# A change to a kernel

A Trainium2 kernel in Tile. Each change is traced through the code before it is run; then its result is given, and at the end why.

## The inputs

From the reference program:

~~~python
D_MODEL = 1024
BATCH = 1
SEQ = 512
DEPTH = 2
N_MIXERS = 4
DN_ALPHA = (2.0 * DEPTH) ** 0.25
DN_BETA = (8.0 * DEPTH) ** -0.25
LN_EPS = 1e-5
GDN_HEADS = 8
GDN_DK = D_MODEL // GDN_HEADS
GDN_DV = D_MODEL // GDN_HEADS
GDN_CONV = 4
GDN_CHUNK = 64
RET_HEADS = 4
RET_DK = D_MODEL // RET_HEADS
RET_DV = 2 * D_MODEL // RET_HEADS
RET_CHUNK = 128
RET_ROPE_BASE = 10000.0
GMLP_CHUNK = 128
GMLP_WIDTH = 2 * D_MODEL
GMLP_GROUPS = 8
SB_HEADS = 16
SB_DH = D_MODEL // SB_HEADS
SB_BLOCK = 128
FFN_HIDDEN = ((8 * D_MODEL // 3 + 255) // 256) * 256
FFN_CONV = 3
F32 = jnp.float32
DEPTH_2 = 1
HG_HEADS = 4
HG_HD = 128
HG_WIDTH = HG_HEADS * HG_HD
HG_CHUNK = 64
NSA_HEADS = 8
NSA_KV_HEADS = 2
NSA_HD = 64
NSA_GROUP = NSA_HEADS // NSA_KV_HEADS
NSA_WIDTH = NSA_HEADS * NSA_HD
NSA_KV_WIDTH = NSA_KV_HEADS * NSA_HD
N_BRANCH = 3
CMP_BLOCK = 32
CMP_STRIDE = 16
CMP_HIDDEN = 256
SLC_BLOCK = 64
SLC_TOPK = 16
SLC_Q_CHUNK = 64
WIN = 512
WIN_Q_BLOCK = 128
ROPE_DIM = NSA_HD // 4
def setup_inputs(seed=0):
    out = dict(first_inputs(seed))
    for name, value in second_inputs(seed + 1).items():
        if name != "x":
            out[name + "_2"] = value
    return out
def setup_inputs(seed=0):
    import zlib
    import numpy as np
    out = dict(_drawn_inputs(seed))
    spreads = {}
    factors = {'cond_b': 8.0,
     'ada_b': 4.429,
     'ffn_conv_b': 8.0,
     'gdn_norm_w': 8.0,
     'norm1_g_2': 6.833,
     'hg_norm_g_2': 22.073,
     'q_norm_g_2': 93.804,
     'k_norm_g_2': 30.593,
     'pe_cmp_2': 200.0,
     'norm2_g_2': 20.198,
     'conv_b_2': 20.775}
    for name, (base, spread) in spreads.items():
        noise = np.random.default_rng([zlib.crc32(name.encode()), seed]).standard_normal(out[name].shape)
        drawn = base * np.exp(spread * noise) if base else spread * noise
        out[name] = __import__('jax').numpy.asarray(drawn.astype(out[name].dtype))
    for name, factor in factors.items():
        out[name] = (out[name] * factor).astype(out[name].dtype)
    return out
~~~

## The kernel

This version passes the check below. Parts that the changes do not touch are left out, as marked.

~~~python
import math
from contextlib import ExitStack
from itertools import chain
import numpy as np
import concourse.bass as bass
import concourse.tile as tile
from concourse import mybir
from concourse._compat import with_exitstack
import concourse._compat as _compat
def _warn_once_fixed(msg, *args, **kwargs):
    kwargs.pop("level", None)
_compat.warn_once_per_call_stack = _warn_once_fixed
# ... lines 13 to 22 left out
OP = mybir.AluOpType
# ... lines 24 to 26 left out
T = 512
# ... lines 28 to 104 left out
def kernel_body(ctx: ExitStack, tc: tile.TileContext, a, out: bass.AP, stop=99):
# ... lines 106 to 120 left out
    V, A, G, PE = [Engine(e) for e in (nc.vector, nc.scalar, nc.gpsimd, nc.tensor)]
    def nosync(later, earlier):
        tc.add_manual_dep(later.ins, earlier.ins.name,
                          mybir.DependencyInfo(mybir.DependencyClass.NoSync, mybir.DependencyReason.DATA), reason="order")
    cpool = ctx.enter_context(tc.tile_pool(name="cpool", bufs=1))
    wpool = ctx.enter_context(tc.tile_pool(name="wpool", bufs=1))
    apool = ctx.enter_context(tc.tile_pool(name="apool", bufs=1))
    tpool = ctx.enter_context(tc.tile_pool(name="tpool", bufs=1))
    psum = ctx.enter_context(tc.tile_pool(name="psum", bufs=1, space=PSUM))
# ... lines 130 to 132 left out
    def act(o, i, func, **kw):
        name = SETS.get(func)
        if name is None:
            return A.activation(o, i, func, **kw)
        if table[0] != name:
            load = A.preload_act_table_set(name)
            for u in table[2]:
                nosync(load, u)
            table[:3] = [name, load, []]
        r = A.activation(o, i, func, **kw)
        nosync(r, table[1])
        table[2].append(r)
        return r
    UK = 2
# ... lines 147 to 160 left out
        return psum.tile([P, T], F32, name=name, tag="mm", bufs=4)
    def psp(name="ps"):
        return psum.tile([P, T], F32, name=name, tag="ps", bufs=4)
# ... lines 164 to 187 left out
        maskr[mi] = cpool.tile([P, P], F32R, name="maskr%d" % mi)
        V.tensor_copy(maskr[mi], mk)
    ones = cpool.tile([P, P], F32, name="ones")
    V.memset(ones, 1.0)
    zero1 = cpool.tile([P, 1], F32, name="zero1")
    V.memset(zero1, 0.0)
    keep = cpool.tile([P, T], F32, name="keep")
    V.memset(keep, 1.0)
    V.memset(keep[:, 0:T:P], 0.0)
    def ccol(v, name):
        t_ = cpool.tile([P, 1], F32, name=name)
        V.memset(t_, v)
        return t_
    eps_l = ccol(1e-5 / (ALPHA * ALPHA), "eps_l")
    eps_r = ccol(1e-6, "eps_r")
    for half, src in ((0, vec), (1, vecb)):
        pv = psp("pv")
        for k in range(3):
            PE.transpose(pv[:, k * P:(k + 1) * P], src[:, k * P:(k + 1) * P], ident)
        V.tensor_copy(vecT[:, half * 384:half * 384 + 384], pv[:, :384])
    def col(name, k=0, n=1):
        o = VOFF[name] + k
        return vecT[:, o:o + n]
    ahead = {}
    def wload(src, k0, nk, c0):
        raw = wpool.tile([P, UK, 256], F32, name="wr", tag="wr", bufs=4)[:, :nk]
        SP.dma_start(raw, rows(src[k0 * P:(k0 + nk) * P, c0:c0 + 256]))
        return raw
    def wunit(src, k0, nk, c0):
        raw = ahead.pop((k0, c0)) if (k0, c0) in ahead else wload(src, k0, nk, c0)
        tick()
        return split_unit(raw, nk, 256)
    def split_unit(raw, nk, n):
        hi = wpool.tile([P, UK, 256], F32R, name="wh", tag="wh", bufs=3)[:, :nk, :n]
        lo = wpool.tile([P, UK, 256], F32R, name="wl", tag="wl", bufs=3)[:, :nk, :n]
        act(hi, raw, AF.Copy)
        V.tensor_sub(lo, raw, hi)
        return hi, lo
    def mm3(ps, w, h, first, last):
        PE.matmul(ps, w[0], h[0], start=first, stop=False)
        PE.matmul(ps, w[0], h[1], start=False, stop=False)
        pace[1] = PE.matmul(ps, w[1], h[0], start=False, stop=last)
    def skew(jobs):
        for t in range(max(len(j) + u for u, j in enumerate(jobs))):
            for u in range(len(jobs)):
                if 0 <= t - u < len(jobs[u]):
                    jobs[u][t - u]()
            yield
# ... lines 236 to 241 stand in the diff
        kt = len(hs) if feed is None else 8
        def products(k, cells):
            h = hs[k]
            if gn or not late_low:
                for ps, hi, lo in cells:
                    mm3(ps, (hi, lo), h, k == 0, k == kt - 1)
                return
            for ps, hi, lo in cells:
                PE.matmul(ps, hi, h[0], start=k == 0, stop=False)
                PE.matmul(ps, lo, h[0], start=False, stop=False)
            for ps, hi, lo in cells:
                pace[1] = PE.matmul(ps, hi, h[1], start=False, stop=k == kt - 1)
        for gn, grp in enumerate(groups):
            pss = []
            for g in grp:
                pss.append([(mmp if len(pss) < 2 else psp)() for _ in range(2)])
            held = []
            for k0 in range(0, kt, UK):
                nk = min(UK, kt - k0)
                if len(hs) <= k0:
                    feed(k0)
                us = [wunit(src, k0, nk, g[0]) for g in grp]
                if split_last and gn == len(groups) - 1 and k0 >= kt - 2 * UK:
                    held += [(k0 + k, us[0][0][:, k], us[0][1][:, k]) for k in range(nk)]
                    continue
# ... lines 267 to 272 stand in the diff
                    for k, hi, lo in held:
                        products(k, [(pss[0][n], hi[:, n * P:n * P + P], lo[:, n * P:n * P + P])])
                    for f in evac(grp[0][1] * 2 + n, pss[0][n]) or []:
                        f()
                yield
                continue
            for _ in skew([evac(g[1] * 2 + n, pss[gi][n]) or [] for gi, g in enumerate(grp) for n in range(2)]):
                pass
    def dense_tm(hs, src, c0, evac):
        kt = len(hs)
        ps = [psum.tile([P, T], F32, name="mmt", tag="mm", bufs=4)[:, :256] for _ in range(4)]
        for k0 in range(0, kt, UK):
            hi, lo = wunit(src, k0, UK, c0)
            for k in range(k0, k0 + UK):
                for i in range(4):
                    ts = slice(i * P, (i + 1) * P)
                    hh, hl = hs[k][0][:, ts], hs[k][1][:, ts]
                    PE.matmul(ps[i], hh, hi[:, k - k0], start=k == 0, stop=False)
                    PE.matmul(ps[i], hh, lo[:, k - k0], start=False, stop=False)
                    pace[1] = PE.matmul(ps[i], hl, hi[:, k - k0], start=False, stop=k == kt - 1)
        for i in range(4):
            evac(i, ps[i])
    def split(src, pool=None, names=("hh", "hl")):
        pool = pool or (at, at)
        hi, lo = pool[0](F32R, names[0]), pool[1](F32R, names[1])
        act(hi, src, AF.Copy)
        V.tensor_sub(lo, src, hi)
        return hi, lo
    def affine_split(src, ca, cb, first=False):
        hi, lo = at(F32R, "hh"), at(F32R, "hl")
        f = tt("hf")
        a_, v_ = (f, hi) if first else (hi, f)
        V.tensor_scalar(v_, src, ca, cb, op0=OP.mult, op1=OP.add)
        act(a_, src, AF.Identity, bias=cb, scale=ca)
        table[3] = V.tensor_sub(lo, f, hi)
        return hi, lo
    def rsqrt_newton(dst, y0, v, eps, tmp):
        V.scalar_tensor_tensor(tmp, y0, -0.5, y0, op0=OP.mult, op1=OP.mult)
        V.scalar_tensor_tensor(tmp, v, eps, tmp, op0=OP.add, op1=OP.mult)
        V.scalar_tensor_tensor(dst, tmp, 1.5, y0, op0=OP.add, op1=OP.mult)
    X = cpool.tile([P, 8, T], F32, name="X")
    ecol = cpool.tile([P, 8], F32, name="ecol")
    e2col = cpool.tile([P, 8], F32, name="e2col")
    act(e2col, col("c_2", 0, 8), AF.Silu)
    mod = [cpool.tile([P, 48], F32, name=f"mod{l}") for l in range(3)]
    def rows_to_cols(ps, nblk, dst, bias, nq=4):
        sb = tt("rowsb")
        act(sb[:, :nblk * P], ps[:, :nblk * P], AF.Copy)
        pt = psp("pt")
        for b in range(nblk):
            PE.transpose(pt[:, b * P:(b + 1) * P], sb[:, b * P:(b + 1) * P], ident)
        V.tensor_tensor(dst.rearrange("p (q b) -> p b q", b=nblk),
                        pt[:, :nblk * P].rearrange("p (b r) -> p b r", b=nblk)[:, :, 0:P:P // nq],
                        bias.rearrange("p (q b) -> p b q", b=nblk), op=OP.add)
    pc = psp("pc")
# ... lines 328 to 355 left out
    for i in range(4):
        for hf in range(2):
            xt_ = at(name="xin")
            SP.dma_start(xt_, a["x"][0, i * P:(i + 1) * P, hf * T:(hf + 1) * T])
            xin.append(xt_)
# ... lines 361 to 365 left out
    def first_mod(b):
        pa = psp("pa")
        acc = aws[b, 0]
        if b:
            nosync(V.tensor_scalar(acc, acc, ecol[:, 0:1], None, op0=OP.mult), table[3])
            for k in range(1, 8):
                V.scalar_tensor_tensor(acc, aws[b, k], ecol[:, k:k + 1], acc, op0=OP.mult, op1=OP.add)
        for k in range(1 if b else 8):
            for u in range(2):
                PE.matmul(pa[64 * u:64 * u + 64, :256],
                          ones[:, :64] if b else ecol[:, k:k + 1].to_broadcast([P, 64]),
# ... lines 377 to 379 left out
        act(sb[:, :256], pa[:, :256], AF.Copy)
        pt = psp("pt")
# ... lines 382 to 385 left out
        V.tensor_tensor(m3, pt[:, :256].rearrange("p (j r) -> p j r", j=2)[:, :, 0:P:64], b3_, op=OP.add)
# ... lines 387 to 392 left out
    def ada_jobs(w, e, m, bname, vecs):
        for v in vecs:
            for n in (2 * v, 2 * v + 1):
                acc = []
                for k0 in range(0, 8, 2):
                    jobs.append((w, e, m, bname, n, k0, acc))
    def ada_step():
        if jobs:
# ... lines 401 to 403 left out
            late.append((jobs.pop(0), aw))
        if len(late) > 1 or (late and not jobs):
            (w, e, m, bname, n, k0, acc), aw = late.pop(0)
            if k0 == 0:
                acc.append(wpool.tile([P, T], F32, name="adacc", tag="adacc", bufs=2))
                paced(V.tensor_scalar(acc[0], aw[:, 0], e[:, 0:1], None, op0=OP.mult))
            else:
                V.scalar_tensor_tensor(acc[0], aw[:, 0], e[:, k0:k0 + 1], acc[0], op0=OP.mult, op1=OP.add)
            V.scalar_tensor_tensor(acc[0], aw[:, 1], e[:, k0 + 1:k0 + 2], acc[0], op0=OP.mult, op1=OP.add)
            if k0 == 6:
                q, v = n % 2, n // 2
                if q == 0:
                    adps[0] = psp("pad")
                ps = adps[0]
                PE.matmul(ps[64 * q:64 * q + 64], ones[:, :64], acc[0], start=True, stop=True,
                          tile_position=(0, 64 * q))
                if q == 1:
                    rows_to_cols(ps, 4, m[:, v * 8:(v + 1) * 8], col(bname, v * 8, 8), 2)
    def tick():
        cnt[0] += 1
        if cnt[0] % pace[0] == 0:
            ada_step()
    def ada_finish():
        while jobs or late:
            ada_step()
    for k in range(8):
        px = mmp("px")
        for i in range(4):
            PE.transpose(px[:, i * P:(i + 1) * P], xin[2 * i + k // 4][:, (k % 4) * P:(k % 4 + 1) * P], ident)
        act(X[:, k], px, AF.Copy)
    def out_x():
        for i in range(4):
            for hf in range(2):
                po = psp("po")
                for k in range(4):
                    PE.transpose(po[:, k * P:(k + 1) * P], X[:, hf * 4 + k, i * P:(i + 1) * P], ident)
                ob = tt("ob")
                if hf:
                    V.tensor_copy(ob, po)
                else:
                    act(ob, po, AF.Copy)
                SP.dma_start(out[0, i * P:(i + 1) * P, hf * T:(hf + 1) * T], ob)
    def plus1(dst, src):
        V.tensor_scalar(dst, src, 1.0, None, op0=OP.add)
    def residual_norm(hs, src, gcol):
        s1, s2, m0 = tt("s1"), tt("s2"), tt("m0")
        st = {}
        def square(j):
# ... lines 452 to 457 stand in the diff
                G.tensor_tensor(s1, X[:, 0], X[:, 1], op=OP.add)
# ... lines 459 to 480 stand in the diff
                PE.matmul(p2, ones, square(j), start=False, stop=j == 7)
        dense_fm(hs, src, [[(g * 256, g)] for g in range(4)], evac, split_last=True)
        p1, p2 = st["p"]
        d2, dl = tt("d2"), tt("dl")
        act(d2, p1, AF.Square, scale=1.0 / D)
        act(dl, p1, AF.Copy, scale=1.0 / D)
        var = tt("var")
        V.scalar_tensor_tensor(var, p2, 1.0 / D, d2, op0=OP.mult, op1=OP.subtract)
        y0 = tt("y0")
        act(y0, var, AF.Ln, bias=eps_l)
        act(y0, y0, AF.Exp, scale=-0.5)
        for j in range(8):
            if j < 2:
                V.tensor_sub(X[:, j], X[:, j], dl)
            else:
                G.tensor_tensor(X[:, j], X[:, j], dl, op=OP.subtract)
        rsqrt_newton(y0, y0, var, eps_l, d2)
        return y0
    def gain_cols(l, s):
        g1 = sm("g1", 8)
        V.tensor_scalar(g1, mod[l][:, s * 8:s * 8 + 8], 1.0 / ALPHA, 1.0 / ALPHA, op0=OP.mult, op1=OP.add)
        return g1
    def after_norm(y0, l, which, ml, sc, sh):
        o = (2 * l + which) * 8
        g, b = col("ln_g", o, 8), col("ln_b", o, 8)
        res = []
        if ml is not None:
            ca, cb = sm("ca", 8), sm("cb", 8)
            V.scalar_tensor_tensor(ca, mod[ml][:, sc * 8:sc * 8 + 8], 1.0, g, op0=OP.add, op1=OP.mult)
            V.scalar_tensor_tensor(cb, mod[ml][:, sc * 8:sc * 8 + 8], 1.0, b, op0=OP.add, op1=OP.mult)
            V.tensor_add(cb, cb, mod[ml][:, sh * 8:sh * 8 + 8])
        for j in range(8):
            V.tensor_mul(X[:, j], X[:, j], y0)
            if ml is not None:
                res.append(affine_split(X[:, j], ca[:, j:j + 1], cb[:, j:j + 1], j == 0))
        for j in range(8):
            r = act(X[:, j], X[:, j], AF.Identity, bias=b[:, j:j + 1], scale=g[:, j:j + 1])
            if ml is not None:
                nosync(r, table[3])
        return res
    def conv(ps, dst, taps, bias=None):
        K = len(taps)
        if bias is None:
            act(dst, ps, AF.Identity, scale=taps[K - 1])
        else:
            act(dst, ps, AF.Identity, scale=taps[K - 1], bias=bias)
        for s in range(1, K):
            V.scalar_tensor_tensor(dst[:, s:], ps[:, :T - s], taps[K - 1 - s], dst[:, s:],
                                   op0=OP.mult, op1=OP.add)
    def ffn(l, hs):
        gate = {}
        hid, hidb = {}, {}
        def ev(tag, ps):
            j = tag % 64
            def g0():
                gate[j] = tt("fgate")
                conv(ps, gate[j], [col("ffn_conv_w", l * 66 + t_ * 22 + j) for t_ in range(3)],
                     col("ffn_conv_b", l * 22 + j))
            def u1():
                if 8 <= j < 14:
                    if j % 2 == 0:
                        hidb[0] = bt(F32R, "ulb")
                    hl = hidb[0][:, j % 2]
                else:
                    hl = (zt if j >= 14 else at)(F32R, "ul")
                hid[j] = split(gate[j], (at, lambda *_: hl), ("uh", "ul"))
            if tag < 64:
                return [g0, lambda: act(gate[j], gate[j], AF.Silu)]
            return [lambda: V.tensor_mul(gate[j], gate[j], ps), u1]
# ... lines 550 to 556 stand in the diff
        w = a["gdn_w_in"]
        kT, qT, zT, vt = {}, {}, {}, {}
        ssq = cpool.tile([P, 64], F32, name="ssq")
        def taps(j):
            return [col("gdn_conv_w", t_ * 24 + j) for t_ in range(4)]
        def transposed(src):
            pt = psp("ptr")
            for c in range(4):
                PE.transpose(pt[:, c * P:(c + 1) * P], src[:, c * P:(c + 1) * P], ident)
            return pt
        def ev(tag, ps):
            kind, h = tag // 16, tag % 16
            if kind == 3:
                zT[h] = zt(name="zT")
                return [lambda: act(zT[h], ps, AF.Silu)]
            st = {}
            def s0():
                st["a"] = tt("gacc")
                conv(ps, st["a"], taps((8, 0, 16)[kind] + h))
            def s1():
                acc = d = st["a"]
                if kind < 2:
                    d = at(name="kT" if kind == 0 else "qT")
                    (kT if kind == 0 else qT)[h] = d
                act(d, acc, AF.Silu)
                st["pt"] = transposed(d)
            def s2():
                pt = st["pt"]
                if kind == 2:
                    vt[h] = at(name="vt")
                    V.tensor_tensor(vt[h].rearrange("p (c d) -> p c d", c=4), pt.rearrange("p (c d) -> p c d", c=4),
                                    b3(beta[:, h * 4:h * 4 + 4], P), op=OP.mult)
                    return
                junk = tt("junk")
                for c in range(4):
                    o = kind * 32 + h * 4 + c
                    act(junk[:, c * P:(c + 1) * P], pt[:, c * P:(c + 1) * P], AF.Square, accum_out=ssq[:, o:o + 1])
            return [s0, s1, s2]
        dense_fm(hs, w, [[(1024, 0), (1280, 1), (1536, 2)], [(1792, 3)]], ev, feed)
        pab = mmp("pab")
        for k0 in range(0, 8, 4):
            abw = wpool.tile([P, UK, 256], F32, name="wr", tag="wr", bufs=4).rearrange(
                "p a b -> p (a b)").rearrange("p (k n) -> p k n", k=4)
            V.memset(abw, 0.0)
            SP.dma_start(abw[:, :, :16], rows(w[k0 * P:(k0 + 4) * P, 4096:4112]))
            hi, lo = split_unit(abw.rearrange("p k n -> p (k n)").rearrange("p (a b) -> p a b", a=2), 2, 256)
            hi, lo = [x.rearrange("p a b -> p (a b)").rearrange("p (k n) -> p k n", k=4) for x in (hi, lo)]
            for k in range(4):
# ... lines 605 to 612 left out
        act(u[:16], pab[:16], AF.Identity, bias=par[:16, 0:1], scale=misc[:16, 0:1])
# ... lines 614 to 616 left out
        V.scalar_tensor_tensor(sp[:16], u[:16], 0.0, e1[:16], op0=OP.max, op1=OP.add)
        V.tensor_scalar(sp[:16], sp[:16], par[:16, 2:3], None, op0=OP.mult)
        V.tensor_tensor_scan(u[:16], keep[:16], sp[:16], 0.0, op0=OP.mult, op1=OP.add)
        pab2 = psp("pab2")
# ... lines 621 to 633 left out
        pgl = psp("pgl")
# ... lines 635 to 660 left out
        prt = psp("prt")
# ... lines 662 to 667 left out
        def decayed(h, lhs, rhs, roff, dst):
            pk = psp("pk")
            pr = psp("pr")
# ... lines 671 to 685 left out
        for h in range(8):
# ... lines 687 to 689 left out
            for b in range(4):
# ... lines 691 to 693 left out
                else:
                    act(diag[bs, 4 * h:4 * h + 4, :], u3[bs, :, bs], AF.Copy)
# ... lines 696 to 710 left out
        dense_fm(hs, w, [[(g * 256, 8 + g)] for g in range(4)], ev)
        l2norm(32)
        V.tensor_scalar(rq, rq, P ** -0.5, None, op0=OP.mult)
        dense_fm(hs, w, [[(2048 + g * 256, 16 + g)] for g in range(4)], ev)
# ... lines 715 to 718 left out
        def four(f, lhs, rhs):
            pq = psp("pq")
# ... lines 721 to 724 left out
        def acopy(pq):
            o = tt("tb")
            act(o, pq, AF.Copy)
# ... lines 728 to 747 left out
        dense_fm(hs, w, [[(3072 + g * 256, 24 + g)] for g in range(4)], ev)
# ... lines 749 to 759 left out
        def gated_norm(c):
# ... lines 761 to 765 left out
            def n1():
                act(ro, r2, AF.Ln, bias=eps_r)
                act(ro, ro, AF.Exp, scale=-0.5)
# ... lines 769 to 771 left out
            def scaled(h0):
                def f():
                    for h in range(h0, h0 + 2):
                        act(O[c, h], O[c, h], AF.Copy, scale=ro[:, h:h + 1])
# ... lines 776 to 782 left out
            def gated(h):
                def f():
# ... lines 785 to 787 left out
                    if c == 3:
                        res.append(split(zT[h]))
# ... lines 790 to 793 left out
        def step(c, h):
            cs, j, h0 = slice(c * P, c * P + P), h * 4 + c, h // 4 * 4
            d = {}
            def s0():
                if h == h0 and c < 3:
                    pk = psp("pkt")
# ... lines 800 to 802 left out
                    act(kts[c, h0], pk, AF.Copy)
# ... lines 804 to 809 left out
                p1, p2 = mmp("sc1"), psp("sc2")
                d["p"] = [p1[:, :P], p1[:, P:2 * P], p1[:, 2 * P:3 * P], p2[:, :P], p2[:, P:2 * P]]
                if c == 0:
                    d["rp"] = vt[h][:, cs]
                else:
# ... lines 815 to 818 left out
                    V.scalar_tensor_tensor(d["rp"], d["p"][0], brg[:, j:j + 1], vt[h][:, cs], op0=OP.mult, op1=OP.add)
                    act(d["oi"], d["p"][3], AF.Copy, scale=egc[:, j:j + 1])
            def s1():
# ... lines 822 to 826 left out
                act(d["vn"], d["p"][1], AF.Copy)
            def s2():
                if c < 3:
# ... lines 830 to 832 left out
                    else:
                        V.scalar_tensor_tensor(S[h], S[h], eglast[:, j:j + 1], d["p"][2], op0=OP.mult, op1=OP.add)
                PE.matmul(d["p"][4], Aq[h][:, cs], d["vn"], start=True, stop=True)
                if c == 0:
                    act(O[c, h], d["p"][4], AF.Copy)
                else:
                    V.tensor_add(O[c, h], d["oi"], d["p"][4])
                jk = qt("jk")
                act(jk, O[c, h], AF.Square, accum_out=oss[:, j:j + 1])
            return [s0, s1, s2]
        steps = [step(c, h) for c in range(4) for h in range(8)]
        strict[0] = True
        norms = []
        for t in range(len(steps) + 2):
            for u in range(3):
                if 0 <= t - u < len(steps):
                    steps[t - u][u]()
            for q in norms:
                for f in q.pop(0):
                    f()
            norms = [q for q in norms if q]
            if t >= 9 and (t - 9) % 8 == 0:
                norms.append(gated_norm((t - 9) // 8))
        for q in norms:
            for piece in q:
                for f in piece:
                    f()
        strict[0] = False
        return res
    def retention(hs):
        w = a["ret_w_in"]
        rot = bt(name="rot")
        SP.dma_start(rot[:, 0], consts[:, COFF["rcos"]:COFF["rcos"] + T])
        SP.dma_start(rot[:, 1], consts[:, COFF["rsin"]:COFF["rsin"] + T])
        gam = [bt(name="gam") for _ in range(2)]
        for i in range(2):
            o = COFF["gam"] + i * 2 * T
            SP.dma_start(gam[i], consts[:, o:o + 2 * T].rearrange("p (h t) -> p h t", h=2))
        R, held = {}, {}
        def ev_qk(j, ps):
            held[j] = ps
            if j % 2 == 0:
                return
            p1, p2 = held.pop(j - 1), held.pop(j)
            d1, d2 = at(name="rq1"), at(name="rq2")
            m2, m4 = tt("m2"), tt("m4")
            V.tensor_mul(d1, p1, rot[:, 0])
            V.tensor_mul(m2, p2, rot[:, 1])
            G.tensor_tensor(d1, d1, m2, op=OP.subtract)
            V.tensor_mul(d2, p1, rot[:, 1])
            V.tensor_mul(m4, p2, rot[:, 0])
            G.tensor_tensor(d2, d2, m4, op=OP.add)
            R[j - 1], R[j] = d1, d2
# ... lines 886 to 892 stand in the diff
            half = at(name="AT2") if h % 2 == 0 else half
            place = {0: tiles[0], 1: tiles[1][:, :384], 3: tiles[1][:, 384:], 2: half[:, (h % 2) * 256:(h % 2) * 256 + 256]}
            for j in range(4):
                n = T - j * P
                ps = psp("rsc")
                for d in range(2):
                    PE.matmul(ps[:, :n], R[8 + 2 * h + d][:, j * P:(j + 1) * P], R[2 * h + d][:, j * P:],
                              start=d == 0, stop=d == 1)
                V.tensor_mul(place[j], ps[:, :n], gam[h // 2][:, h % 2, :n])
                AT[h, j] = place[j]
        vv = {}
        def ev_v(cc):
            def f(i, ps):
                h, hf = cc // 2, cc % 2
                if hf == 0:
                    vv[i, h] = at(name="rv")
                act(vv[i, h][:, hf * 256:hf * 256 + 256], ps, AF.Copy)
            return f
        for cc in range(8):
            dense_tm(hs, w, 2048 + cc * 256, ev_v(cc))
        gate = {}
        spare = bt(name="rgb")
        def ev_g(j, ps):
            gate[j] = zt(name="rg") if j < 8 else at(name="rg") if j < 14 else spare[:, j - 14]
            act(gate[j], ps, AF.Silu)
        dense_fm(hs, w, [[(4096 + g * 256, g)] for g in range(8)], ev_g)
        res = []
        for h in range(4):
            o = []
            st, mv, rsd, tm = sm("bst", 24), sm("bmv", 8), sm("brs", 4), sm("btm", 4)
            for i in range(4):
                po = psp("rpo")
                for j in range(i + 1):
                    PE.matmul(po, AT[h, j][:, (i - j) * P:(i - j + 1) * P], vv[j, h], start=j == 0, stop=j == i)
                V.bn_stats(st[:, 6 * i:6 * i + 6], po)
                V.bn_aggr(mv[:, 2 * i:2 * i + 2], st[:, 6 * i:6 * i + 6])
                oi = tt("ro")
                act(oi, po, AF.Copy)
                o.append(oi)
            act(rsd, mv[:, 1:8:2], AF.Ln, bias=eps_r)
            act(rsd, rsd, AF.Exp, scale=-0.5)
            rsqrt_newton(rsd, rsd, mv[:, 1:8:2], eps_r, tm)
            for i in range(4):
                V.tensor_scalar(o[i], o[i], mv[:, 2 * i:2 * i + 1], rsd[:, i:i + 1], op0=OP.subtract, op1=OP.mult)
            for d in range(4):
                pt = psp("rpt")
                for i in range(4):
                    PE.transpose(pt[:, i * P:(i + 1) * P], o[i][:, d * P:(d + 1) * P], ident)
                g = gate[4 * h + d]
                V.tensor_mul(g, g, pt)
                res.append(split(g))
        return res
    def rms_split(gname, sc, sh, pr=None):
        ca = sm("ca", 8)
        V.scalar_tensor_tensor(ca, mod[2][:, sc * 8:sc * 8 + 8], 1.0, col(gname, 0, 8), op0=OP.add, op1=OP.mult)
        if pr is None:
            pr = psp("prms")
            for j in range(8):
                sq = tt("sq")
                act(sq, X[:, j], AF.Square)
                PE.matmul(pr, ones, sq, start=j == 0, stop=j == 7)
        var, y0, tm = tt("var"), tt("y0"), tt("tm")
        act(var, pr, AF.Copy, scale=1.0 / D)
        act(y0, pr, AF.Ln, bias=eps_r, scale=1.0 / D)
        act(y0, y0, AF.Exp, scale=-0.5)
        rsqrt_newton(y0, y0, var, eps_r, tm)
        res = []
        for j in range(8):
            t_ = tt("xr")
            V.tensor_mul(t_, X[:, j], y0)
            res.append(affine_split(t_, ca[:, j:j + 1], mod[2][:, sh * 8 + j:sh * 8 + j + 1], j == 0))
        return res
    def residual_gen(hs, src, gi, squares=None):
        s2 = tt("s2") if squares is not None else None
        def evac(j, ps):
            V.scalar_tensor_tensor(X[:, j], ps, mod[2][:, gi * 8 + j:gi * 8 + j + 1], X[:, j],
                                   op0=OP.mult, op1=OP.add)
            if squares is None:
                return
            sq = s2 if j == 0 else tt("sq")
            act(sq, X[:, j], AF.Square)
            if 0 < j < 6:
# ... lines 975 to 981 stand in the diff
    def residual2(*args):
        for _ in residual_gen(*args):
            pass
    def ffn2(hs):
        gate, hid, hidb = {}, {}, {}
        def taps(j):
            return [col("conv_w_2", t_ * 44 + j) for t_ in range(3)], col("conv_b_2", j)
        def ev(tag, ps):
            j = tag % 64
            acc = tt("facc")
            def g1():
                gate[j] = acc
                act(acc, acc, AF.Silu)
            def u2():
                if 8 <= j < 14:
                    if j % 2 == 0:
                        hidb[0] = bt(F32R, "ulb")
                    hl = hidb[0][:, j % 2]
                else:
                    hl = (zt if j >= 14 else at)(F32R, "ul")
                hid[j] = split(gate[j], (at, lambda *_: hl), ("uh", "ul"))
            if tag < 64:
                return [lambda: conv(ps, acc, *taps(j)), g1]
            return [lambda: conv(ps, acc, *taps(22 + j)),
                    lambda: G.tensor_tensor(gate[j], gate[j], acc, op=OP.mult), u2]
# ... lines 1007 to 1013 stand in the diff
        paced(SP.dma_start(posi, a["positions_2"].rearrange("o (i p) -> p (o i)", p=P)))
        posf = cpool.tile([P, 4], F32, name="posf")
        V.tensor_copy(posf, posi)
        inv = cst("inv")
        ang, rn, rs, rc = [cpool.tile([P, 4, 8], F32, name="rope%d" % i) for i in range(4)]
        V.tensor_tensor(ang, posf.unsqueeze(2).to_broadcast([P, 4, 8]), inv.unsqueeze(1).to_broadcast([P, 4, 8]),
                        op=OP.mult)
        magic = 12582912.0
        V.tensor_scalar(rn, ang, 1.0 / (2.0 * math.pi), magic, op0=OP.mult, op1=OP.add)
        V.tensor_scalar(rn, rn, magic, None, op0=OP.subtract)
        c1 = 6.28125
        c2 = float(np.float32(np.floor((2.0 * math.pi - c1) * 2.0 ** 19) / 2.0 ** 19))
        c3 = 2.0 * math.pi - c1 - c2
        for cv in (c1, c2, c3):
            V.scalar_tensor_tensor(ang, rn, -cv, ang, op0=OP.mult, op1=OP.add)
        V.tensor_scalar(rc, ang, math.pi / 2, None, op0=OP.add)
        V.tensor_scalar(rn, rc, math.pi, None, op0=OP.is_gt)
        V.scalar_tensor_tensor(rc, rn, -2.0 * math.pi, rc, op0=OP.mult, op1=OP.add)
        pi_ = 3.1415925
        for r_ in (ang, rc):
            V.tensor_scalar(r_, r_, pi_, -pi_, op0=OP.min, op1=OP.max)
        act(rs, ang, AF.Sin)
        act(rc, rc, AF.Sin)
        gq = cpool.tile([P, 64], F32, name="gq")
        gk = cpool.tile([P, 192], F32, name="gk")
        paced(SP.dma_start(gq, a["q_norm_g_2"].to_broadcast([P, 64])))
        paced(SP.dma_start(gk, a["k_norm_g_2"].rearrange("o b d -> o (b d)").to_broadcast([P, 192])))
        V.tensor_scalar(gq, gq, 0.125, None, op0=OP.mult)
        lbc = cpool.tile([P, 4, 4], F32, name="lbc")
        l0, l1 = col("lb_logits_2", 0, 4), col("lb_logits_2", 4, 4)
        lb, olb, lnolb, ltm = [lbc[:, i] for i in range(4)]
        paced(V.tensor_tensor(ltm, l0, l1, op=OP.max))
        V.tensor_sub(lb, l0, ltm)
        V.tensor_sub(olb, l1, ltm)
        act(lb, lb, AF.Exp)
        act(olb, olb, AF.Exp)
        V.tensor_add(olb, olb, lb)
        V.reciprocal(olb, olb)
        V.tensor_mul(lb, lb, olb)
        V.tensor_scalar(olb, lb, -1.0, 1.0, op0=OP.mult, op1=OP.add)
        act(lnolb, olb, AF.Ln)
        return rs, rc, gq, gk, lb, olb, lnolb
    def mixer2(hs):
        w = a["w_in_2"][0]
        rs, rc, gq, gk, lb, olb, lnolb = tables
        imask = bt(I32, "imask").rearrange("p a (l t) -> p (a l) t", t=P)
        SP.dma_start(imask, a["imask"])
        hq, hk, hb, hg, hv = {}, {}, {}, {}, {}
        def ev_h(tag, ps):
            kind, h = tag // 8, tag % 8
            if kind == 0:
                z, e = tt("hz"), tt("he")
                hk[h], hb[h] = at(name="hk"), at(name="hb")
                def s0():
                    act(z, ps, AF.Copy)
                    V.scalar_tensor_tensor(e, z, -1.0, z, op0=OP.mult, op1=OP.min)
                    act(e, e, AF.Exp)
                def s1():
# ... lines 1072 to 1074 left out
                def s2():
                    act(hk[h], hk[h], AF.Exp, bias=lnolb[:, h:h + 1])
                    act(e, e, AF.Exp)
                def s3():
                    act(e, e, AF.Ln, bias=lb[:, h:h + 1], scale=olb[:, h:h + 1])
                    V.tensor_tensor_scan(hb[h], keep, e, 0.0, op0=OP.mult, op1=OP.add)
                return [s0, s1, s2, s3]
# ... lines 1082 to 1091 left out
        def ev_kv(br):
            def f(i, ps):
# ... lines 1094 to 1097 left out
                act(K[i][:, br * P:(br + 1) * P], ps[:, :P], AF.Copy)
                if br == 0:
                    act(K[i][:, 384:], ps[:, P:], AF.Copy)
                else:
                    act(VV[i][:, br - 1, :, 0:64], ps[:, P:].rearrange("p (g d) -> p g d", g=2), AF.Copy)
                if br == 2:
                    sq = tt("nsq")
                    G.tensor_tensor(sq[:, :384], K[i][:, :384], K[i][:, :384], op=OP.mult)
                    V.tensor_reduce(ssk[:, i * 6:i * 6 + 6], sq[:, :384].rearrange("p (n d) -> p n d", d=64),
                                    axis=AX.X, op=OP.add)
            return f
        def ev_q(hf):
            def f(i, ps):
                if hf == 0:
                    Q[i] = at(name="nQ")
                act(Q[i][:, hf * 256:(hf + 1) * 256], ps, AF.Copy)
                if hf == 1:
                    sq = tt("nsq")
                    G.tensor_tensor(sq, Q[i], Q[i], op=OP.mult)
                    V.tensor_reduce(ssq_[:, i * 8:i * 8 + 8], sq.rearrange("p (n d) -> p n d", d=64),
                                    axis=AX.X, op=OP.add)
            return f
        def nsa_norm(ss, r_):
# ... lines 1121 to 1123 left out
            act(r_, r_, AF.Exp, scale=-0.5)
# ... lines 1125 to 1150 left out
        act(gz[:32], pg[:32], AF.Copy)
        dense_fm(hs, w, [[(512, 0), (768, 1)]], ev_h)
# ... lines 1153 to 1157 left out
        pgt = psp("pgt")
# ... lines 1159 to 1172 left out
        for kv in range(2):
            yts.append(at(name="ycmp"))
        for i in range(4):
# ... lines 1176 to 1186 left out
            pc_ = psp("pcmp")
# ... lines 1188 to 1190 left out
            for kv in range(2):
                y3 = yts[kv].rearrange("p (g t) -> p g t", g=2)
                V.tensor_copy(y3[0:64, :, i * 64:(i + 1) * 64], pcv[0:64, kv, :, 0:P:2])
                act(y3[64:128, :, i * 64:(i + 1) * 64], pcv[64:128, kv, :, 1:P:2], AF.Copy)
# ... lines 1195 to 1198 left out
            act(kh_r[:, :, 0, :], s3, AF.Copy)
# ... lines 1200 to 1203 left out
            for src, dst in ((kh, KT1), (kl, KT2)):
                pk = psp("pkt")
                for n in range(4):
                    PE.transpose(pk[:, n * P:(n + 1) * P], src[:, n * P:(n + 1) * P], ident)
                for br in range(2):
# ... lines 1209 to 1212 left out
                    else:
                        act(o, ps3, AF.Copy)
        dense_fm(hs, w, [[(0, 4)], [(256, 5)]], ev_h)
        nsa_norm(ssq_, rnq)
        QT1 = {}
        for i in range(4):
# ... lines 1219 to 1222 left out
            for g in range(2):
# ... lines 1224 to 1226 left out
                act(qv[:, :, 0, :], s3, AF.Copy)
                V.tensor_tensor(qv[:, :, 1, :], s3, qv[:, :, 0, :], op=OP.subtract)
                pq = psp("pqT")
# ... lines 1230 to 1232 left out
                act(QT1[i, g], pq, AF.Copy)
        def ev_hi(hf):
            def f(i, ps):
                if hf == 0:
                    hv[i] = at(name="hv")
                act(hv[i][:, hf * 256:hf * 256 + 256], ps, AF.Copy)
# ... lines 1239 to 1241 left out
        dense_fm(hs, w, [[(1536, 8)], [(1792, 9)]], ev_h)
        kc = []
        vcm = at(name="vcm")[:, :130].rearrange("p (g d) -> p g d", g=2)
        def compress():
            nonlocal kc
            for kv in range(2):
                for g in range(2):
                    y = yts[kv][:, g * 256:(g + 1) * 256]
                    for half in range(2):
                        o = xk[kv][half][:, :, g * 32:g * 32 + 31]
                        yy = y[:, half * 8:half * 8 + 248].rearrange("p (n l) -> p l n", l=8)
                        V.tensor_tensor(o, yy, col("pe_cmp_2", kv * 16 + half * 8, 8).unsqueeze(2).to_broadcast([P, 8, 31]),
                                        op=OP.add)
                        V.memset(xk[kv][half][:, :, g * 32 + 31:g * 32 + 32], 0.0)
            yield
            pw = psp("pw1")
            for k0 in range(0, 16, 2):
                raw = []
                for kv in range(2):
                    raw.append(wpool.tile([P, UK, 256], F32, name="wr", tag="wr", bufs=4))
# ... lines 1262 to 1270 left out
            ph = psp("pch")
# ... lines 1272 to 1276 left out
            for kv in range(2):
                w2.append(wpool.tile([P, UK, 256], F32, name="wr", tag="wr", bufs=4)[:, :, :128].rearrange(
# ... lines 1279 to 1282 left out
            pk2, pv2 = psp("pk2"), psp("pv2")
# ... lines 1284 to 1292 left out
            act(kc[0], pk2[:, :64], AF.Copy)
# ... lines 1294 to 1299 left out
        def hgrn_head(h):
# ... lines 1301 to 1305 left out
            def job(l):
# ... lines 1307 to 1315 left out
                def s1():
                    xv, = views(d[l])
                    act(xv[:, :, 1, :], xv[:, :, 1, :], AF.Exp)
                    act(xv[:, :, 0, :], xv[:, :, 0, :], AF.Exp, scale=-1.0)
                def s2():
# ... lines 1321 to 1332 left out
                return [nop, nop, nop, s3, s4] if l == 7 else [s0, s1, s2, s3, s4]
            def state():
# ... lines 1335 to 1342 left out
                def s1():
                    act(d["ke"], d["ke"], AF.Exp)
                def s2():
                    V.tensor_mul(d["ke"], d["ke"], k)
                    G.tensor_tensor(d["qe"], d["qe"], q, op=OP.mult)
                def s3():
# ... lines 1349 to 1352 left out
                    act(d["ke"][:, :384], pt[:, :384], AF.Copy)
                def s4():
# ... lines 1355 to 1360 left out
                    for c in (1, 2):
                        cs = slice(c * P, c * P + P)
                        V.scalar_tensor_tensor(S[:, cs], S[:, (c - 1) * P:c * P], eb[:, c:c + 1], pS[:, cs],
                                               op0=OP.mult, op1=OP.add)
                return [s0, s1, s2, s3, nop, s4]
            def out():
                ss, r_, tm = sm("hss", 4), sm("hr", 4), sm("htm", 4)
                def o0():
# ... lines 1369 to 1376 left out
                    act(d["o"], d["po"], AF.Copy)
# ... lines 1378 to 1383 left out
                def o3():
                    act(r_, ss, AF.Ln, bias=eps_r)
                    act(r_, r_, AF.Exp, scale=-0.5)
                def o4():
                    rsqrt_newton(r_, r_, ss, eps_r, tm)
                def o5():
                    for c in range(4):
                        cs = slice(c * P, c * P + P)
                        act(d["o"][:, cs], d["o"][:, cs], AF.Copy, scale=r_[:, c:c + 1])
# ... lines 1393 to 1397 left out
                def o7():
                    hout[h] = (at(F32R, "hh"), at(F32R, "hl"))
                    act(hout[h][0], hg[h], AF.Copy)
# ... lines 1401 to 1427 left out
        st = {}
        turns = [(g, i) for g in range(2) for i in range(4)]
        def score_stream():
            for turn, (g, i) in enumerate(turns):
# ... lines 1432 to 1435 left out
                act(q2[:64], q1[:64], AF.Copy)
                nm = sm("nm", 12).rearrange("p (r b) -> p r b", b=3)
                last = None
                for r0 in range(0, 4, w):
                    for br in range(2):
# ... lines 1441 to 1447 left out
                        if last:
                            V.tensor_reduce(*last, axis=AX.X, op=OP.max, negate=True)
# ... lines 1450 to 1459 left out
                V.tensor_reduce(*last, axis=AX.X, op=OP.max, negate=True)
                yield
                V.tensor_reduce(nm[:, :, 0], p3, axis=AX.X, op=OP.max, negate=True)
# ... lines 1463 to 1467 left out
                pm = mmp("nmt")
                for r in range(4):
                    PE.transpose(pm[:, r * P:(r + 1) * P], mx[:, r, :], ident)
                act(q2[64:], pm[64:], AF.Copy)
                st[g, i] = q2
# ... lines 1473 to 1484 left out
        def item(g, i, b, j, den, setup):
# ... lines 1486 to 1488 left out
            def s0():
                if setup:
                    setup()
                q1, q2 = QT1[i, g], st[g, i]
                ps = psp("nst")
# ... lines 1494 to 1508 left out
            def s1():
                if j == 0:
                    den["po"] = psp("npo")[:, :260].rearrange("p (r d) -> p r d", r=4)
# ... lines 1512 to 1520 left out
            def s2():
# ... lines 1522 to 1525 left out
                if b == 0:
                    for r in range(4):
                        act(acc[:, r], po[:, r, :64], AF.Copy, scale=t_[:, r, b:b + 1])
# ... lines 1529 to 1531 left out
            def s3():
                if b:
                    G.tensor_tensor(den["acc"], den["acc"], d["x"], op=OP.add)
            return [s0, s1, s2, s3] if last else [s0, s1]
        def gather(g):
            for kt in range(2):
# ... lines 1538 to 1542 left out
                act(hi, pt, AF.Copy)
                V.tensor_sub(lo, pt, hi)
                nout.append((hi, lo))
        def attention(score):
# ... lines 1547 to 1549 left out
            for t_ in range(n + 3):
                if t_ < n:
                    while its[t_][0] not in st:
# ... lines 1553 to 1558 left out
                while owed >= 1:
# ... lines 1560 to 1576 left out
    hs = []
    def feed(k0):
        first_mod(k0 // 2)
        plus1(sc1[:, k0:k0 + 2], mod[0][:, 8 + k0:10 + k0])
        for k in (k0, k0 + 1):
            hs.append(affine_split(X[:, k], sc1[:, k:k + 1], mod[0][:, k:k + 1]))
    hs = gdn(hs, feed)
    if stop == 0:
        for k in range(8):
            V.tensor_add(X[:, k], hs[k][0], hs[k][1])
# ... lines 1587 to 1589 left out
    hs = after_norm(y0, 0, 0, 0, 4, 3)
# ... lines 1591 to 1597 left out
    hs = after_norm(y0, 0, 1, 1, 1, 0)
# ... lines 1599 to 1602 left out
    hs = retention(hs)
    y0 = residual_norm(hs, a["ret_w_out"], gain_cols(1, 2))
    hs = after_norm(y0, 1, 0, 1, 4, 3)
# ... lines 1606 to 1613 left out
    hs = rms_split("norm1_g_2", 1, 0)
    hs = mixer2(hs)
    if stop == 5:
        for k in range(8):
            V.tensor_add(X[:, k], hs[k][0], hs[k][1])
        return out_x()
    squares = []
    residual2(hs, a["w_out_2"][0, T:], 2, squares)
    if stop == 6:
        return out_x()
    hs = rms_split("norm2_g_2", 4, 3, squares[0])
    ffn2(hs)
    out_x()
_USED = ["x", "cond_w", "ada_w", "ffn_up", "ffn_down", "gdn_w_in", "gdn_a_log", "gdn_dt_bias", "gdn_w_out",
         "ret_w_in", "ret_w_out", "positions_2", "w_ada_2", "w_in_2", "q_norm_g_2", "k_norm_g_2",
         "w_cmp1_2", "w_cmp2_2", "w_out_2", "w_up_2", "w_down_2"]
def build(inputs, stop=99):
# ... lines 1631 to 1635 left out
    for name, k in VEC:
        v = np.asarray(inputs["ada_b"])[int(name[-1])] if name in ("ada_b0", "ada_b1") else np.asarray(inputs[name])
        parts.append(v.reshape(k, P))
    parts.append(np.zeros((VROWS - sum(k for _, k in VEC), P), np.float32))
# ... lines 1640 to 1654 left out
~~~

## The check

Each version is built for the chip and then run in the instruction-level simulator with its race detector on. The run must end, and the outputs must be finite and agree with the reference within bounds. A version can fail by a data race, a semaphore race, a deadlock, NaN or inf, wrong values, a read of memory that it has not written, or a refusal by the build. The simulator fills memory that was never written with NaN and refuses most reads of bytes that still belong to an earlier tile. Tile gives a tile its slot at its first write; tiles of one tag take their slots in the order in which the code first writes them, while other ready work may be reordered; a deadlock over slots is found when the kernel is built. The race detector takes semaphore waits and drains, with what follows from them, as order. Queue order serves between TensorE's matmuls and transposes, except in the row-tile case below; on another engine it does not order a compute instruction's write after an earlier compute instruction's read, whatever the distance. It also counts as data races, when nothing orders them, two engines on one PSUM bank and 32-partition quadrant, reads included; two matmuls from different row tiles of one tiling mode into one bank and quadrant; and two Pool instructions in which different Q7 cores both read or both write the same 16 partitions, the cores being counted from each operand's start partition. A wait on an engine's compute instruction covers its earlier compute instructions. Most reads of SBUF or PSUM bytes last written under another tensor's name are refused, padding included.

## Change 1, to the kernel above

~~~diff
--- before.py
+++ after.py
@@ -236,6 +236,7 @@
     def dense_fm(*args, **kw):
         for _ in dense_gen(*args, **kw):
             pass
+    later = []
     def dense_gen(hs, src, groups, evac, feed=None, split_last=False, late_low=False):
         if callable(hs):
             hs = hs()
@@ -267,6 +268,10 @@
                 for k in range(nk):
                     products(k0 + k, [(pss[gi][n], hi[:, k, n * P:n * P + P], lo[:, k, n * P:n * P + P])
                                       for gi, (hi, lo) in enumerate(us) for n in range(2)])
+                for x in later:
+                    x[0] -= 1
+                while later and later[0][0] <= 0:
+                    later.pop(0)[1]()
                 yield
             if held:
                 for n in range(2):
@@ -452,6 +457,22 @@
             sq = s2 if j == 0 else tt("sq")
             act(sq, X[:, j], AF.Square)
             return sq
+        def shift():
+            pm = psp("pm")
+            PE.matmul(pm, ones, s1, start=True, stop=True)
+            act(m0, pm, AF.Copy, scale=1.0 / 512)
+            for i in range(8):
+                V.tensor_sub(X[:, i], X[:, i], m0)
+        def squares():
+            V.scalar_tensor_tensor(s1, m0, -4.0, s1, op0=OP.mult, op1=OP.add)
+            for i in range(4):
+                sq = square(i)
+                if i:
+                    V.tensor_add(s2, s2, sq)
+        def sums():
+            p1, p2 = st["p"] = psp("p1"), psp("p2")
+            PE.matmul(p1, ones, s1, start=True, stop=False)
+            PE.matmul(p2, ones, s2, start=True, stop=False)
         def evac(j, ps):
             V.scalar_tensor_tensor(X[:, j], ps, gcol[:, j:j + 1], X[:, j], op0=OP.mult, op1=OP.add)
             if j == 1:
@@ -459,22 +480,12 @@
             elif j in (2, 3, 4, 5):
                 G.tensor_tensor(s1, s1, X[:, j], op=OP.add)
             if j == 3:
-                pm = psp("pm")
-                PE.matmul(pm, ones, s1, start=True, stop=True)
-                act(m0, pm, AF.Copy, scale=1.0 / 512)
-                for i in range(8):
-                    V.tensor_sub(X[:, i], X[:, i], m0)
-                V.scalar_tensor_tensor(s1, m0, -4.0, s1, op0=OP.mult, op1=OP.add)
-                for i in range(4):
-                    sq = square(i)
-                    if i:
-                        V.tensor_add(s2, s2, sq)
+                later.append([1, shift])
+                later.append([2, squares])
             if j in (4, 5):
                 V.tensor_add(s2, s2, square(j))
             if j == 5:
-                p1, p2 = st["p"] = psp("p1"), psp("p2")
-                PE.matmul(p1, ones, s1, start=True, stop=False)
-                PE.matmul(p2, ones, s2, start=True, stop=False)
+                later.append([2, sums])
             if j > 5:
                 p1, p2 = st["p"]
                 PE.matmul(p1, ones, X[:, j], start=False, stop=j == 7)
@@ -550,7 +561,7 @@
         groups = [[(0, 0), (FF, 32)]]
         for g in range(1, 11):
             groups += [[(g * 256, g)], [(FF + g * 256, 32 + g)]]
-        dense_fm(hs, a["ffn_up"][l], groups, ev)
+        dense_fm(hs, a["ffn_up"][l], groups, ev, late_low=True)
         g2 = gain_cols(l, 5)
         return residual_norm([hid[j] for j in range(22)], a["ffn_down"][l], g2)
     def gdn(hs, feed):
@@ -886,7 +897,7 @@
         order = []
         for h in range(4):
             order += [(1024 + h * 256, 4 + h), (h * 256, h)]
-        dense_fm(hs, w, [order[:2]] + [[o] for o in order[2:]], ev_qk)
+        dense_fm(hs, w, [order[:2]] + [[o] for o in order[2:]], ev_qk, late_low=True)
         AT = {}
         for h in range(4):
             tiles = [at(name="AT") for _ in range(2)]
@@ -975,7 +986,7 @@
                 V.tensor_add(s2, s2, sq)
             if j == 5:
                 squares.append(psp("prms"))
-                PE.matmul(squares[0], ones, s2, start=True, stop=False)
+                later.append([1, lambda: PE.matmul(squares[0], ones, s2, start=True, stop=False)])
             if j > 5:
                 PE.matmul(squares[0], ones, sq, start=False, stop=j == 7)
         return dense_gen(hs, src, [[(g * 256, g)] for g in range(4)], evac, split_last=squares is not None)
@@ -1007,7 +1018,7 @@
         groups = [[(0, 0), (FF, 32)]]
         for g in range(1, 11):
             groups += [[(g * 256, g)], [(FF + g * 256, 32 + g)]]
-        dense_fm(hs, a["w_up_2"][0], groups, ev)
+        dense_fm(hs, a["w_up_2"][0], groups, ev, late_low=True)
         residual2([hid[j] for j in range(22)], a["w_down_2"][0], 5)
     def small_tables():
         posi = cpool.tile([P, 4], I32, name="posi")
~~~

### Trace

1. The hunks in order.
 - a: `later = []`, a list shared by every `dense_gen`.
 - b: inside the k0 loop, after `products`, each entry of `later` is counted down and due entries are called.
 - c: `shift`, `squares` and `sums` hold old inline code. They touch PSUM tag "ps" (pm, p1, p2), s1, s2, m0, X.
 - d: `evac` at j 3 appends [1, shift] and [2, squares]; at j 5 it appends [2, sums].
 - e, f, h: `late_low=True` for ffn up, retention q/k and ffn2 up; this reorders the matmuls of group 0.
 - g: in `residual_gen`, the opening matmul of `squares[0]` becomes a `later` entry with count 1.

2. `late_low`: is each accumulation group still opened first and closed last? `if gn or not late_low` sends only gn 0 to the new branch. For k=0, each cell gets `hi, h[0]` with `start=k == 0`, then `lo, h[0]`; after all cells, `hi, h[1]` with `stop=k == kt - 1`. The same three products are issued per cell. Group 0 has up to four cells: two mmp banks and two psp banks, each its own bank, all [P, T] at full array size. TensorE writes land in issue order, as the Trainium skill's PSUM page states. No start clears another cell's bits. `pace[1]` is still set. The branch closes.

3. `residual_norm` with kt = 8 (the gdn result). Groups are g = 0..3.
 - End of group 0: evac 0 and 1, s1 = X0 + X1.
 - End of group 1: evac 2 and 3 add X2 and X3, then append the two entries.
 - Group 2, k0 = 0: the counts become 0 and 1, and shift runs: pm = ones times s1, m0 written, all eight X reduced by m0.
 - k0 = 2: squares runs: s1 becomes s1 - 4·m0, `square(0)` writes s2, i = 1..3 add to it.
 - k0 = 4 and 6: nothing is due.
 - evac 4 and 5 then add to the shifted X, s1 and s2. The old values are reproduced.

4. Group 3 of the same call is the last, with `split_last=True`. [2, sums] waits from evac 5. The condition `k0 >= kt - 2 * UK` is k0 >= 4. Trips k0 = 0 and 2 reach the countdown, so sums runs at k0 = 2. Trips 4 and 6 take `continue`. evac 6 then finds `st["p"]` and adds with `start=False` after the `start=True`. For kt = 16 and 22 there are more trips before the held ones. With kt = 8 the count is met exactly.

5. PSUM slots in these calls: p1 and p2 hold two "ps" slots, while `ada_step` can hold pad and pt, four in all, equal to `bufs=4`. pm is read by `act(m0, pm, ...)` at once and freed. Each new tile is first written where it is created. s1 is written by G, then read by PE and rewritten by V; Tile tracks these dependencies through the tiles. A closed point.

6. `residual_gen` has the same held trips. How long is hs there? The call is `residual2(hs, a["w_out_2"][0, T:], 2, squares)`. T is 512. The mixer's output widths are HG_WIDTH = 4·128 = 512 and NSA_WIDTH = 8·64 = 512, so the source from row T on has 512 rows, four blocks of 128. `gather` appends two pairs per g, `for kt in range(2)`, and there are two g, so `nout` has four pairs. Hence kt = `len(hs)` = 4. The return line of `mixer2` is left out; the `stop == 5` branch indexes eight hs. Eight would need 1024 rows past T, which these widths do not provide, so the main path has kt = 4.

7. That call run by hand: `split_last=squares is not None` is True because squares is the empty list, not None.
 - Groups 0 to 2 take trips k0 = 0 and 2 and reach the countdown with `later` empty.
 - evac 5 of group 2 runs `squares.append(psp("prms"))` and `later.append([1, ...])`.
 - Group 3: kt - 2·UK = 0, so k0 = 0 satisfies `k0 >= 0`, goes to held and takes `continue`; k0 = 2 does the same. The countdown line is never reached.
 - `if held:` runs the products and calls evac 6 and evac 7, with no countdown.

8. What does evac 6 then do? `PE.matmul(squares[0], ones, sq, start=False, stop=j == 7)` is the first write to the prms tile. The opening matmul with s2, which carries the squares of blocks 0 to 5, has not been issued. evac 7 adds block 7. After that `rms_split("norm2_g_2", 4, 3, squares[0])` reads pr for var and y0. The delayed entry fires only at the first trip of `ffn2`'s up product, after those reads in program order, so Tile places it after them.

9. What value is in pr? The PSUM page says a matmul without `first_mm` adds where the written-bit is set and overwrites where it is clear. Where bits are clear, pr is the sum for blocks 6 and 7 only, about a quarter of the channels. Where they are set, the remains of an earlier "ps" tile are added. Neither gives the sum over 1024 channels. Scaling by 1/D leaves var far too small or arbitrary, so y0, the normalised input of the last ffn, and the residual into X are wrong. Under the first reading the norm factor is about double.

10. Which form does it show first? The later reads by ScalarE touch bytes that PE has just written under prms, so they are not refused as another tensor's bytes. The accumulate itself could count as a read of an earlier tile's data, or a negative remainder could make `AF.Ln` give NaN; both depend on the bank's previous bits and contents, which the printed lines do not fix. The lost term is certain.

11. Does the stray matmul hang? s2 and prms stay live until `ffn2`'s first trip. Group 0 there takes two psp banks plus prms, three of four. For s2, the bufs count of `tt` lies in left-out lines, so a slot stall through `rms_split` cannot be judged. No dependency cycle is visible in PSUM.

12. Weighing: the `residual_norm` moves and `late_low` hold. In the last mixer's output product every trip of the last group is held, so the opening matmul is skipped past its readers. That holds on every schedule. The forecast is finite wrong values, with a refused stale accumulate second and NaN third.

Verdict before the run: it gives wrong values (chance of passing: 4 in 100).

### Result

The version read memory that it had not written, or went out of bounds.

~~~text
RuntimeError: Attempt to read data for psum tensor prms_17957 (id: 780) accessed memory that's potentially conflicting with
  - nst_17668 (line 163, id: 765)
~~~

## Trying a fix

Steps 7, 8 and 10 already found it: with every trip held, the accumulate of `evac` 6 is the first access to prms_17957 (id 780), and its read meets bytes of the earlier nst_17668 (id 765, line 163). Pending entries must be called before the held evacuations.

~~~diff
--- before.py
+++ after.py
@@ -278,4 +278,6 @@
                     for k, hi, lo in held:
                         products(k, [(pss[0][n], hi[:, n * P:n * P + P], lo[:, n * P:n * P + P])])
+                    while later:
+                        later.pop(0)[1]()
                     for f in evac(grp[0][1] * 2 + n, pss[0][n]) or []:
                         f()
~~~

The opening matmul now follows the held products of block 6 and precedes `evac` 6, so `start=True` comes before both additions and `later` is empty when `rms_split` reads. The `residual_norm` calls are unaffected, since `sums` has run by their trip k0 = 2. No tile is added and `s2` is released before the next `sq`. The remaining risk is a fault in the final `late_low` product, which the failed run may not have reached. Chance of passing: 90 in 100.

The patched version passed the check.

The pass confirms that draining before the held evacuations restores the `start=True` matmul ahead of the accumulates, and that the product of `ffn2` brings no further fault; no chip run was made. The patch cures the order and keeps the deferral, but it ignores the counts of entries still pending there. "Pending entries must be called before the held evacuations" is too strong: issuing this matmul inline at j == 5 also serves. No other printed call needs mending. That every trip is held rests on kt = 4, and the return line of `mixer2` is left out; the refusal bears it out, since with kt = 8 the entry would have run at k0 = 0 of the last group, before `evac` 6.

## Why change 1 failed

The rule is the Trainium skill's PSUM page: a matmul without `first_mm` adds to the stored data wherever the written-bit is set, so a group that is opened by a `start=True` matmul needs that matmul first. Before the change, evac 5 issued that matmul itself, so no count of trips could skip it. On a chip, by that page, the late opening leaves stale sums added or overwritten without an error, and the squares of blocks 0 to 5 missing from what `rms_split` reads (not run).

The trace in hindsight. Steps 6 to 8 reached the cause; step 12 chose the wrong outcome. Step 10 said the refused read and NaN "depend on the bank's previous bits and contents, which the printed lines do not fix", and step 12 ranked lost terms first. What was not followed is who last wrote a "ps" slot. Where their writers are printed, such tiles are filled by matmuls and fp32 transposes, and the PSUM page says these set the bits on the columns written. Another `first_mm` clears them, but it sets its own columns again. So a `start=False` first write to a used slot can be expected to read the earlier tile's bytes in some columns. The check's text says such a read is refused, and it comes before any output is compared. Step 9's "where they are set, the remains of an earlier "ps" tile are added" already contained the answer.

Steps 2 and 11 also miscounted banks: `(mmp if len(pss) < 2 else psp)()` tests how many column groups are already in `pss`, so a group 0 of two column groups takes four `mmp` banks and no `psp` bank. The cells still have a bank each, and neither count bears on the failure.

To carry over. When a group's opening `start=True` matmul is deferred to a queue, check for every kt that its entry is called before the first `start=False` one. If it is not, the accumulate reads the slot's earlier tile wherever the written-bits are set, and this checker refuses that before it compares values.
